# A change to a kernel

A Trainium2 kernel in Tile for eight cores. Each change is traced through the code before it is run; then its result is given, and at the end why.

## The inputs

From the reference program:

~~~python
D_MODEL = 1024
BATCH = 1
SEQ = 1024
DEPTH = 2
GRID_W = 64
CTX_LEN = 256
N_MIXERS = 2
MIXER_ATTN = 0
MIXER_POOL = 1
N_HEADS = 8
HEAD_DIM = 64
V_DIM = 2 * HEAD_DIM
QK_WIDTH = N_HEADS * 2 * HEAD_DIM
V_WIDTH = N_HEADS * V_DIM
ROPE_BASE = 10000.0
ROPE_PAIRS_PER_AXIS = HEAD_DIM // 4
POOL_WINDOWS = (2, 4, 8, 16)
N_POOL_GROUPS = len(POOL_WINDOWS)
POOL_GROUP = D_MODEL // N_POOL_GROUPS
D_FF = -(-8 * D_MODEL // (3 * 256)) * 256
Q_BLOCK = 128
ALPHA = (2.0 * DEPTH) ** 0.25
BETA = (8.0 * DEPTH) ** -0.25
LN_EPS = 1e-5
N_MOD = 6
N_ATTN_LAYERS = (DEPTH + 1) // 2
N_POOL_LAYERS = DEPTH // 2
kernel_name = "hybrid_diffattn_pool_dit_backbone"
_drawn_inputs = setup_float32
def setup_float32(seed: int = 0) -> dict:
    key = jax.random.key(0)
    ks = jax.random.split(key, 16)
    D = D_MODEL
    f32 = jnp.float32
    return {
        "x": jax.random.normal(ks[0], (BATCH, SEQ, D), f32),
        "c": jax.random.normal(ks[1], (BATCH, D), f32),
        "ctx": jax.random.normal(ks[2], (BATCH, CTX_LEN, D), f32),
        "c_ctx": jax.random.normal(ks[3], (D,), f32),
        "w_mod": jax.random.normal(ks[4], (DEPTH, D, N_MOD * D), f32) * (0.5 * D ** -0.5),
        "b_mod": jax.random.normal(ks[5], (DEPTH, N_MOD * D), f32) * 0.01,
        "ln_g": 1.0 + 0.02 * jax.random.normal(ks[6], (DEPTH, 2, D), f32),
        "ln_b": 0.02 * jax.random.normal(ks[7], (DEPTH, 2, D), f32),
        "attn_w_qkv": jax.random.normal(ks[8], (N_ATTN_LAYERS, D, QK_WIDTH + QK_WIDTH + V_WIDTH), f32) * D ** -0.5,
        "attn_lambda": 0.1 * jax.random.normal(ks[9], (N_ATTN_LAYERS, 4, HEAD_DIM), f32),
        "attn_subln_g": 1.0 + 0.02 * jax.random.normal(ks[10], (N_ATTN_LAYERS, V_DIM), f32),
        "attn_w_o": jax.random.normal(ks[11], (N_ATTN_LAYERS, V_WIDTH, D), f32) * (V_WIDTH ** -0.5 * BETA),
        "pool_w": jax.random.normal(ks[12], (N_POOL_LAYERS, N_POOL_GROUPS, POOL_GROUP, POOL_GROUP), f32) * (POOL_GROUP ** -0.5 * BETA),
        "pool_scale": 0.5 + 0.05 * jax.random.normal(ks[13], (N_POOL_LAYERS, D), f32),
        "ffn_w_in": jax.random.normal(ks[14], (DEPTH, D, 2 * D_FF), f32) * D ** -0.5,
        "ffn_w_out": jax.random.normal(ks[15], (DEPTH, D_FF, D), f32) * (D_FF ** -0.5 * BETA),
    }
def setup_float32(seed=0):
    import zlib
    import numpy as np
    out = dict(_drawn_inputs(seed))
    spreads = {}
    factors = {'ctx': 5.329, 'b_mod': 8.0, 'attn_lambda': 8.0, 'attn_subln_g': 33.722, 'pool_scale': 8.0}
    for name, (base, spread) in spreads.items():
        noise = np.random.default_rng([zlib.crc32(name.encode()), seed]).standard_normal(out[name].shape)
        drawn = base * np.exp(spread * noise) if base else spread * noise
        out[name] = __import__('jax').numpy.asarray(drawn.astype(out[name].dtype))
    for name, factor in factors.items():
        out[name] = (out[name] * factor).astype(out[name].dtype)
    return out
def setup_inputs():
    return {k: jnp.asarray(v).astype(jnp.bfloat16) for k, v in setup_float32(0).items()}
~~~

## The kernel

This version passes the check below. Parts that the changes do not touch are left out, as marked.

~~~python
import math
import ml_dtypes
import numpy as np
import concourse.bass as bass
from concourse import mybir
BF = mybir.dt.bfloat16
F32 = mybir.dt.float32
I32 = mybir.dt.int32
ACT = mybir.ActivationFunctionType
ALU = mybir.AluOpType
AX = mybir.AxisListType
GROUPS = [list(range(8))]
ALPHA = math.sqrt(2.0)
EPS = 1e-5
FSH = 352
FT = (0, 128, 224)
NT = (5, 3)
def input_shard_spec():
    ax = ("core_a", "core_b", "hbm")
    return {"w_mod": (None, ax, None), "c": (None, ax), "c_ctx": (ax,)}
def _bf(a):
    return np.ascontiguousarray(a).astype(ml_dtypes.bfloat16)
def _tables():
# ... lines 24 to 29 left out
    t["cos"] = _bf(np.tile(np.cos(ang), (4, 1)))
    t["sin"] = _bf(np.tile(np.sin(ang), (4, 1)))
    perm = np.zeros((128, 128))
# ... lines 33 to 57 left out
        cols = full[:, :, [r * 128 + q for q in d1rows]]
# ... lines 59 to 74 left out
def kernel(tc, ins, outs):
    nc = tc.nc
    T = {k: nc.inline_tensor(v, name="tbl_" + k) for k, v in _tables().items()}
    T = {k: v[:] for k, v in T.items()}
    ins = {k: v[:] for k, v in ins.items()}
    pid = nc.sync.partition_id()
    sy = nc.sync
    SYNC = mybir.DependencyInfo(mybir.DependencyClass.Sync, mybir.DependencyReason.DATA)
    chain = []
    def ld(out, in_):
        d = sy.dma_start(out=out, in_=in_)
        if len(chain) >= 4:
            tc.add_manual_dep(d.ins, chain[-4].ins.name, SYNC, reason="queue depth")
        chain.append(d)
    def lds(out, in_):
        sy.dma_start(out=out, in_=in_)
    def bcast(vec, n):
        return vec.unsqueeze(0).broadcast_to((128, n))
    with tc.sbuf_pool(name="cst", bufs=1) as P, tc.psum_pool(name="ps", bufs=1) as PS:
        def ps1(tag, shape, dt=F32, name="ps"):
            return PS.tile(shape, dt, name=name + tag, tag=tag, bufs=2)
        def ps2(shape, dt=F32, name="psz"):
            return PS.tile(shape, dt, name=name, tag="z", bufs=2)
        def zpair(name):
            return [ps2([128, 512], name=name) for _ in range(2)]
        win, wout = [], []
        def loadw(L, pool):
            wi = pool.tile([128, 2, 8, FSH], BF, name=f"win{L}")
# ... lines 103 to 106 left out
            w2 = pool.tile([128, 3, 1024], BF, name=f"wout{L}")
# ... lines 108 to 114 left out
        E = E_ctx.__enter__()
        wma = E.tile([128, 2048], BF, name="wma")
        cc2 = P.tile([128, 2], BF, name="cc2")
        nc.scalar.dma_start(out=cc2[:, 0:1], in_=ins["c"].rearrange("o d -> d o"))
        nc.scalar.dma_start(out=cc2[:, 1:2], in_=ins["c_ctx"].unsqueeze(1))
        ident = P.tile([128, 128], BF, name="ident")
        nc.scalar.dma_start(out=ident[:], in_=T["ident"][:, :])
        for i in range(2):
            ld(wma[:, i * 1024:(i + 1) * 1024], ins["w_mod"][0, :, i * 1024:(i + 1) * 1024])
        mhalf = P.tile([128, 1], F32, name="mhalf")
        nc.vector.memset(mhalf[:], -0.5)
        rows0 = E.tile([128, 128], BF, name="rows0")
        nc.vector.memset(rows0[:], 0.0)
        rows = E.tile([128, 128], BF, name="rows")
        nc.vector.memset(rows[:], 0.0)
        def ldrows(t, r0, n, src):
            lds(t[r0:r0 + n, :], src.rearrange("(a b) -> a b", b=128))
        ldrows(rows0, 0, 16, ins["b_mod"][0, 0:2048])
        wqkv = E.tile([128, 3, 8, 128], BF, name="wqkv")
        wq_src = ins["attn_w_qkv"][0].rearrange("(k p) c -> p k c", p=128)
        def ldqkv(i):
            for k in range(2):
                ld(wqkv[:, i, 4 * k:4 * k + 4, :], wq_src[:, 4 * k:4 * k + 4, bass.ds(pid * 128 + i * 1024, 128)])
        xs = E.tile([128, 8, 1024], BF, name="xs")
        xv = ins["x"].rearrange("o (j p) d -> p (o j) d", p=128)
        for q in range(8):
            ld(xs[:, q, :], xv[:, q, :])
        ldqkv(1)
        perm = E.tile([128, 128], BF, name="perm")
        lds(perm[:], T["perm"][:, :])
        ldqkv(0)
        cos = E.tile([128, 1024], BF, name="cos")
        ld(cos[:], T["cos"][:, :])
        sin = E.tile([128, 1024], BF, name="sin")
        ld(sin[:], T["sin"][:, :])
        ldqkv(2)
        cs = E.tile([128, 2, 1024], BF, name="cs")
        for q in range(2):
            ld(cs[:, q, :], ins["ctx"].rearrange("o (j p) d -> p (o j) d", p=128)[:, q, :])
        ldrows(rows, 16, 16, ins["b_mod"][0, 3072:5120])
        ldrows(rows, 32, 8, ins["b_mod"][1, 1024:2048])
        ldrows(rows, 40, 16, ins["b_mod"][1, 3072:5120])
        ldrows(rows, 56, 8, ins["ln_g"][0, 0])
        ldrows(rows, 64, 8, ins["ln_b"][0, 0])
        ldrows(rows, 72, 8, ins["ln_g"][0, 1])
        ldrows(rows, 80, 8, ins["ln_g"][1, 0])
        ldrows(rows, 88, 8, ins["ln_b"][1, 0])
        ldrows(rows, 96, 1, ins["attn_subln_g"][0])
        lamv = E.tile([128, 256], BF, name="lamv")
        lds(lamv[:], bcast(ins["attn_lambda"].flatten(), 256))
        gbias = E.tile([8, 512], BF, name="gbias")
        for i in range(4):
            o_ = 2048 + 3072 * (i % 2)
            lds(gbias[2 * i:2 * i + 2, :], ins["b_mod"][i // 2, o_:o_ + 1024].rearrange("(a b) -> a b", b=512))
        gsel = P.tile([64, 8, 128], BF, name="gsel")
        lds(gsel[:], T["gsel"].rearrange("p (j q) -> p j q", j=8))
        wmg = E.tile([128, 4, 1024], BF, name="wmg")
        for i in range(4):
            ld(wmg[:, i, :], ins["w_mod"][i // 2, :, 2048 + 3072 * (i % 2):3072 + 3072 * (i % 2)])
        wo = P.tile([128, 8, 1024], BF, name="wo")
        for h in range(4):
            ld(wo[:, h, :], ins["attn_w_o"][0].rearrange("(h e) d -> e h d", e=128)[:, h, :])
        wmb = E.tile([128, 5, 1024], BF, name="wmb")
# ... lines 178 to 182 left out
        xown = [P.tile([80, 1024], BF, name="xown0"), P.tile([48, 1024], BF, name="xown1")]
        ld(xown[0][:], ins["x"][0, bass.ds(pid * 128, 80), :])
        ld(xown[1][:], ins["x"][0, bass.ds(pid * 128 + 80, 48), :])
        loadw(0, P)
        def exchange(dst, src, **kw):
            with tc.collective(replica_groups=GROUPS, shared_outs=[dst], sems=1) as cc:
                (recv,) = cc.sems
                n = cc.remote_dma_broadcast_einops(dst, src, remote_sem=recv, **kw)
                cc.wait_inc(recv, n, acquire=[dst])
        scv = P.tile([128, 2], BF, name="scv")
        silu = nc.scalar.activation(scv[:], cc2[:], ACT.Silu)
        pm = ps1("S", [128, 32], name="pm")
        for j in range(16):
            nc.tensor.matmul(pm[:, 2 * j:2 * j + 2], wma[:, j * 128:(j + 1) * 128], scv[:], start=True, stop=True)
        mpart = E.tile([128, 32], F32, name="mpart")
        nc.vector.tensor_copy(mpart[:], pm[:])
        mall = E.tile([128, 8, 32], F32, name="mall")
        exchange(mall[:], mpart[:], repeat="R p c -> S p R c")
        pre = nc.scalar.preload_act_table_set("natural_log_exp_and_others")
        tc.add_manual_dep(pre.ins, silu.ins.name, mybir.DependencyInfo(mybir.DependencyClass.NoSync, mybir.DependencyReason.DATA), reason="table order")
        colp0 = ps1("S", [128, 128], BF, name="colp0")
        nc.tensor.transpose(colp0[:], rows0[:], ident[:])
        cols0 = P.tile([128, 16], F32, name="cols0")
        nc.vector.tensor_copy(cols0[:], colp0[:, 0:16])
        nc.vector.tensor_scalar(cols0[:, 8:16], cols0[:, 8:16], 1.0, None, op0=ALU.add)
        mod1 = P.tile([128, 16, 2], F32, name="mod1")
        nc.vector.tensor_reduce(out=mod1[:].rearrange("p a b -> p (a b)"), in_=mall[:].rearrange("p r c -> p c r"), axis=AX.X, op=ALU.add)
        nc.vector.tensor_tensor(mod1[:], mod1[:], cols0[:].unsqueeze(2).broadcast_to((128, 16, 2)), op=ALU.add)
        xT = E.tile([128, 8, 1024], BF, name="xT")
        cT = E.tile([128, 8, 256], BF, name="cT")
        bk = [ps2([128, 1024], BF, name="xz")[:] for _ in range(2)] + [ps1(tg, [128, 1024], BF, name="xb")[:] for tg in ("st", "st", "m", "m", "S", "S")]
        for j in range(8):
            for k in range(8):
                nc.tensor.transpose(bk[k][:, j * 128:(j + 1) * 128], xs[:, j, k * 128:(k + 1) * 128], ident[:])
        def modulate(o, i, k, v):
            if k % 2 == 0:
                nc.scalar.activation(o, i, ACT.Identity, bias=mod1[:, k, v:v + 1], scale=mod1[:, 8 + k, v:v + 1])
            else:
                nc.vector.tensor_scalar(o, i, mod1[:, 8 + k, v:v + 1], mod1[:, k, v:v + 1], op0=ALU.mult, op1=ALU.add)
        for k in range(8):
            modulate(xT[:, k, :].rearrange("p (t j a) -> p j t a", t=8, j=8), bk[k].rearrange("p (j t a) -> p j t a", j=8, t=8), k, 0)
        qA = P.tile([128, 1024], BF, name="qA")
        qB = P.tile([128, 1024], BF, name="qB")
        kA = P.tile([128, 1280], BF, name="kA")
        kB = P.tile([128, 1280], BF, name="kB")
# ... lines 228 to 231 left out
        vaug = P.tile([128, 10, 129], BF, name="vaug")
        nc.gpsimd.memset(vaug[:, :, 128:129], 1.0)
        def rope(i, halves, dstA, dstB):
            for k in range(8):
                for h in range(2):
                    nc.tensor.matmul(halves[h], wqkv[:, i, k, :], xT[:, k, h * 512:(h + 1) * 512], start=(k == 0), stop=(k == 7))
            raw = E.tile([128, 1024], BF, name="raw", tag="raw", bufs=2)
            t1 = E.tile([128, 1024], BF, name="t1", tag="t1", bufs=1)
            t2 = E.tile([128, 1024], BF, name="t2", tag="t2", bufs=1)
            for h in range(2):
                hs = slice(h * 512, (h + 1) * 512)
                nc.scalar.copy(raw[:, hs], halves[h])
            return raw, t1, t2, dstA, dstB
        def rope2(raw, t1, t2, dstA, dstB):
            for h in range(2):
                hs = slice(h * 512, (h + 1) * 512)
                pr = ps1("S", [128, 512], name="prps")
                nc.tensor.matmul(pr[:], perm[:], raw[:, hs], start=True, stop=True)
                nc.vector.tensor_tensor(t1[:, hs], raw[:, hs], cos[:, hs], op=ALU.mult)
                nc.vector.tensor_tensor(t2[:, hs], pr[:], sin[:, hs], op=ALU.mult)
                nc.vector.tensor_tensor(dstA[0:64, hs], t1[0:64, hs], t2[0:64, hs], op=ALU.add)
                nc.vector.tensor_tensor(dstB[64:128, hs], t1[64:128, hs], t2[64:128, hs], op=ALU.add)
        kz = zpair("kps")
        rk = rope(1, [kz[0][:], kz[1][:]], kA, kB)
        qz = [ps1("m", [128, 512], name="qps") for _ in range(2)]
        rq = rope(0, [qz[0][:], qz[1][:]], qA, qB)
        rope2(*rk)
        for kk in range(2):
            cb = ps1("st", [128, 4, 256], BF, name="cb")
            for k4 in range(4):
                for j in range(2):
                    nc.tensor.transpose(cb[:, k4, j * 128:(j + 1) * 128], cs[:, j, (kk * 4 + k4) * 128:(kk * 4 + k4 + 1) * 128], ident[:])
            for k4 in range(4):
                modulate(cT[:, kk * 4 + k4, :], cb[:, k4, :], kk * 4 + k4, 1)
        rope2(*rq)
        ps = ps1("m", [128, 256], name="kcps")
        for k in range(8):
            nc.tensor.matmul(ps[:], wqkv[:, 1, k, :], cT[:, k, :], start=(k == 0), stop=(k == 7))
        nc.scalar.copy(kA[0:64, 1024:1280], ps[0:64, :])
        nc.scalar.copy(kB[64:128, 1024:1280], ps[64:128, :])
        def vproj(t):
            ps = ps1("m", [128, 128], name="vps")
            for k in range(8):
                lhs = xT[:, k, t * 128:(t + 1) * 128] if t < 8 else cT[:, k, (t - 8) * 128:(t - 7) * 128]
                nc.tensor.matmul(ps[:], lhs, wqkv[:, 2, k, :], start=(k == 0), stop=(k == 7))
            nc.scalar.copy(vaug[:, t, 0:128], ps[:])
        gall = P.tile([64, 512], BF, name="gall")
        grow = P.tile([128, 4, 1024], BF, name="grow")
        def gates():
            scvz = E.tile([128, 8, 8], BF, name="scvz")
            nc.vector.memset(scvz[:], 0.0)
            nc.vector.tensor_copy(scvz[:].rearrange("p a b -> p (a b)")[:, 0:64:9], scv[:, 0:1].broadcast_to((128, 8)))
            pg = ps2([8, 512], name="pg")
            for j in range(8):
                nc.tensor.matmul(pg[:], scvz[:, j, :], wmg[:, j // 2, (j % 2) * 512:(j % 2 + 1) * 512], start=(j == 0), stop=(j == 7))
            gp = E.tile([8, 512], BF, name="gp")
            nc.vector.scalar_tensor_tensor(gp[:], gbias[:], 0.125, pg[:], op0=ALU.mult, op1=ALU.add)
            exchange(gall[:], gp[:], repeat="R p c -> S (R p) c")
        def gate_row(i):
            for h in range(2):
                pgb = ps2([128, 512], name="pgb")
                nc.tensor.matmul(pgb[:], gsel[:, 2 * i + h, :], gall[:], start=True, stop=True)
                nc.scalar.mul(grow[:, i, h * 512:(h + 1) * 512], pgb[:], 1.0 / ALPHA)
        def scale_wo():
            for h in (4, 5, 6, 7, 0, 1, 2, 3):
                if h >= 4:
                    for hh in range(2):
                        hs = slice(hh * 512, (hh + 1) * 512)
                        nc.gpsimd.tensor_tensor(wo[:, h, hs], wo[:, h, hs], grow[:, 0, hs], op=ALU.mult)
                else:
                    nc.vector.tensor_tensor(wo[:, h, :], wo[:, h, :], grow[:, 0, :], op=ALU.mult)
        lt = E.tile([128, 2, 64], F32, name="lt")
        lv = lamv[:].rearrange("p (a b e) -> p a b e", a=2, b=2)
        nc.vector.tensor_tensor(lt[:], lv[:, :, 0, :], lv[:, :, 1, :], op=ALU.mult)
        ls = P.tile([128, 2], F32, name="ls")
        nc.vector.tensor_reduce(out=ls[:], in_=lt[:], axis=AX.X, op=ALU.add)
        le = P.tile([128, 2], F32, name="le")
        nc.scalar.activation(le[:], ls[:], ACT.Exp)
        nlam = P.tile([128, 1], F32, name="nlam")
        nc.vector.tensor_tensor(nlam[:], le[:, 1:2], le[:, 0:1], op=ALU.subtract)
        nc.vector.tensor_scalar(nlam[:], nlam[:], -0.2, None, op0=ALU.add)
        mpart2 = P.tile([128, 40], F32, name="mpart2")
        mall2 = P.tile([128, 8, 40], F32, name="mall2")
        cols = P.tile([128, 128], F32, name="cols")
        subg = P.tile([128, 1], F32, name="subg")
        colp = ps1("m", [128, 128], BF, name="colp")
        nc.tensor.transpose(colp[:], rows[:], ident[:])
        nc.vector.tensor_copy(cols[:], colp[:])
        nc.vector.tensor_scalar(subg[:], cols[:, 96:97], 0.8, None, op0=ALU.mult)
        def mods():
            pm2 = ps2([128, 40], name="pm2")
            for j in range(40):
                nc.tensor.matmul(pm2[:, j:j + 1], wmb[:, j // 8, (j % 8) * 128:(j % 8 + 1) * 128], scv[:, 0:1], start=True, stop=True)
            nc.vector.tensor_copy(mpart2[:], pm2[:])
            exchange(mall2[:], mpart2[:], repeat="R p c -> S p R c")
        oT = [P.tile([128, 8, 16 * n], BF, name=f"oT{i}") for i, n in enumerate(NT)]
        oR = [P.tile([128, 8, 16 * n], BF, name=f"oR{i}") for i, n in enumerate(NT)]
        qs, ks = (qB, qA), (kB, kA)
        rsl = (slice(64, 128), slice(0, 64))
        row = (slice(0, 1), slice(64, 65))
        nms = []
        for t in range(3):
            nms.append(P.tile([128, 2, 64], BF, name=f"nm{t}"))
            nc.gpsimd.memset(nms[t][:], 0.0)
        epst = P.tile([128, 1], F32, name="epst")
        nc.vector.memset(epst[:], EPS)
        mxs, pts, avs, oos = {}, {}, {}, {}
        def score_slot(t, kk):
            qsl = slice(t * 128, (t + 1) * 128)
            if kk == 0:
                mxs[t] = P.tile([128, 2, 3], F32, name="mx", tag="mx", bufs=3)
            mx = mxs[t]
            if kk < 4:
                g, h = divmod(kk, 2)
                S = ps1("S", [128, 512], name="S")
                nc.tensor.matmul(S[:], qs[g][:, qsl], ks[g][:, h * 512:(h + 1) * 512], start=True, stop=True)
                nc.vector.tensor_reduce(out=mx[:, g, h:h + 1], in_=S[:], axis=AX.X, op=ALU.max)
            else:
                S = ps1("S", [128, 2, 256], name="S")
                for g in range(2):
                    nc.tensor.matmul(S[:, g, :], qs[g][:, qsl], ks[g][:, 1024:1280], start=True, stop=True)
                nc.vector.tensor_reduce(out=mx[:, :, 2], in_=S[:], axis=AX.X, op=ALU.max)
                nc.vector.tensor_reduce(out=nms[t % 3][:, :, 0:1], in_=mx[:], axis=AX.X, op=ALU.max, negate=True)
        def put_max(t):
            qsl = slice(t * 128, (t + 1) * 128)
            nmT = ps1("S", [128, 128], BF, name="nmT")
            nc.tensor.transpose(nmT[:], nms[t % 3][:].rearrange("p a b -> p (a b)"), ident[:])
            for g in range(2):
                nc.scalar.copy(qs[g][row[g], qsl], nmT[row[g], :])
        def prob_slot(t, kk):
            qsl = slice(t * 128, (t + 1) * 128)
            if kk == 0:
                pts[t] = P.tile([128, 20, 128], BF, name="pt", tag="pt", bufs=2)
            st = ps1("st", [128, 4, 128], name="st")
            for k4 in range(4):
                g, kt = divmod(kk * 4 + k4, 10)
                nc.tensor.matmul(st[:, k4, :], ks[g][:, kt * 128:(kt + 1) * 128], qs[g][:, qsl], start=True, stop=True)
            nc.scalar.activation(pts[t][:, 4 * kk:4 * kk + 4, :], st[:], ACT.Exp, scale=0.125)
        def mix_slot(t, kk):
            if kk == 0:
                avs[t] = ps1("m", [128, 512], name="av")
            av = avs[t][:, 0:258].rearrange("p (g e) -> p g e", g=2)
            for i in range(4 * kk, 4 * kk + 4):
                g, kt = divmod(i, 10)
                nc.tensor.matmul(av[:, g, :], pts[t][:, i, :], vaug[:, kt, :], start=(kt == 0), stop=(kt == 9))
        def finish_slot(t, kk):
            av = avs[t][:, 0:258].rearrange("p (g e) -> p g e", g=2)
            if kk == 0:
                rc = P.tile([128, 2], F32, name="rc", tag="rc", bufs=2)
                nc.vector.reciprocal(rc[:], av[:, :, 128])
                o1 = P.tile([128, 128], F32, name="o1", tag="o1", bufs=2)
                nc.vector.tensor_scalar(o1[:], av[:, 0, 0:128], rc[:, 0:1], nlam[:, 0:1], op0=ALU.mult, op1=ALU.mult)
                oos[t] = P.tile([128, 128], F32, name="oo", tag="oo", bufs=2)
                nc.vector.scalar_tensor_tensor(oos[t][:], av[:, 1, 0:128], rc[:, 1:2], o1[:], op0=ALU.mult, op1=ALU.add)
            elif kk == 1:
                sq = P.tile([128, 128], F32, name="sq", tag="sq", bufs=2)
                ss = P.tile([128, 1], F32, name="ss", tag="ss", bufs=2)
                nc.scalar.activation(sq[:], oos[t][:], ACT.Square, accum_out=ss[:])
                rs_ = P.tile([128, 1], F32, name="rs_", tag="rs_", bufs=2)
                nc.scalar.activation(rs_[:], ss[:], ACT.Ln, bias=epst[:, 0:1], scale=1.0 / 128)
                nc.scalar.activation(rs_[:], rs_[:], ACT.Exp, scale=-0.5)
                oos[t] = (oos[t], rs_)
            elif kk == 2:
                oo, rs_ = oos[t]
                on = P.tile([128, 128], BF, name="on", tag="on", bufs=2)
                nc.vector.tensor_scalar(on[:], oo[:], rs_[:, 0:1], None, op0=ALU.mult)
                oos[t] = on
            elif kk == 3:
                tp = avs[t][:, 384:448].bitcast(BF)
                nc.tensor.transpose(tp, oos[t][:], ident[:])
                ci, tt = (0, t) if t < 5 else (1, t - 5)
                nc.scalar.mul(oT[ci][:, :, tt * 16:(tt + 1) * 16], tp.rearrange("p (s a) -> p s a", s=8), subg[:, 0:1])
        def round_(t):
            for kk in range(5):
                if 0 <= t + 3 < 8:
                    score_slot(t + 3, kk)
                if 0 <= t - 1 < 8:
                    finish_slot(t - 1, kk)
                if 0 <= t + 1 < 8:
                    prob_slot(t + 1, kk)
                if kk == 2 and 0 <= t + 2 < 8:
                    put_max(t + 2)
                if 0 <= t < 8:
                    mix_slot(t, kk)
        def norm(z, n):
            st = P.tile([128, 2, 6], F32, name="bst", tag="bst", bufs=2)
            for h in range(2):
                nc.vector.bn_stats(st[0:n, h, :], z[h][0:n])
            mv = P.tile([128, 2], F32, name="mv", tag="mv", bufs=2)
            nc.vector.bn_aggr(mv[0:n], st[0:n].rearrange("p a b -> p (a b)"))
            rstd = P.tile([128, 1], F32, name="rstd", tag="rstd", bufs=2)
            vv = P.tile([128, 2], F32, name="vv", tag="vv", bufs=2)
            v, w = vv[0:n, 0:1], vv[0:n, 1:2]
            r = rstd[0:n]
            nc.vector.tensor_scalar(v, mv[0:n, 1:2], EPS / (ALPHA * ALPHA), 256.0, op0=ALU.add, op1=ALU.mult)
            nc.vector.tensor_scalar(r.bitcast(I32), v.bitcast(I32), -0.5, float(0x5F3759DF), op0=ALU.mult, op1=ALU.add)
            for c in (3.0, 12.0):
                nc.vector.scalar_tensor_tensor(w, r, v, r, op0=ALU.mult, op1=ALU.mult)
                nc.vector.scalar_tensor_tensor(r, w, -c, r, op0=ALU.add, op1=ALU.mult)
            nmr = P.tile([128, 1], F32, name="nmr", tag="nmr", bufs=2)
            nc.vector.scalar_tensor_tensor(nmr[0:n], mv[0:n, 0:1], -1.0, r, op0=ALU.mult, op1=ALU.mult)
            t = P.tile([128, 1024], BF, name="tn", tag="tn", bufs=3)
            nc.vector.tensor_scalar(t[0:n, 512:1024], z[1][0:n], mv[0:n, 0:1], r, op0=ALU.subtract, op1=ALU.mult)
            nc.scalar.activation(t[0:n, 0:512], z[0][0:n], ACT.Identity, bias=nmr[0:n, 0:1], scale=r)
            return t
        def affine(t, n, i, tag):
            x = P.tile([128, 1024], BF, name="x" + tag, tag="x" + tag, bufs=1)
            nc.vector.tensor_tensor(x[0:n], t[0:n], lnrow[0:n, 0, i, :], op=ALU.mult)
            nc.vector.tensor_tensor(x[0:n], x[0:n], lnrow[0:n, 1, i, :], op=ALU.add)
            return x
        def spread(L, ci, t, n):
            tp = [ps2([128, 4, n], BF, name="ftp") for _ in range(2)]
            for k in (0, 4, 1, 5, 2, 6, 3, 7):
                nc.tensor.transpose(tp[k // 4][:, k % 4, :], t[0:n, k * 128:(k + 1) * 128], ident[0:n, 0:n])
            hs = P.tile([128, 8, 80], BF, name="hs", tag="hs", bufs=2)
            hv = hs[:].rearrange("p k r -> p (k r)")[:, 0:8 * n]
            h3 = hv.rearrange("p (k r) -> p k r", k=8)
            for k in range(4):
                nc.scalar.activation(h3[:, k, :], tp[0][:, k, :], ACT.Identity, bias=Bc[L][:, k:k + 1], scale=Gc[L][:, k:k + 1])
                nc.vector.tensor_scalar(h3[:, 4 + k, :], tp[1][:, k, :], Gc[L][:, k + 4:k + 5], Bc[L][:, k + 4:k + 5], op0=ALU.mult, op1=ALU.add)
            h = Lt.tile([128, 8, 8, n], BF, name="hT", tag=f"hT{ci}", bufs=1)
            exchange(h[:].rearrange("p r k c -> p r (k c)"), hv, repeat="R p c -> S p R c")
            return h
        def ffn(L, ci, hT, nt, b0, b1, part):
            n = (b1 - b0) * 16
            hid = Lt.tile([128, 3, 4, 8, 16], BF, name="hid", tag="hid", bufs=2)
            for f, f0 in enumerate(FT):
# ... lines 459 to 462 left out
                sg = Lt.tile([128, 8, 64], BF, name="sg", tag="sg", bufs=2)
# ... lines 464 to 475 left out
        def new_part(ci, nt):
            return Lt.tile([128, nt, 1024], BF, name="part", tag=f"part{ci}", bufs=1)
        def scatter(ci, nt, part):
            rs = Lt.tile([128, nt, 1024], BF, name="rs", tag=f"rs{ci}", bufs=1)
            exchange(rs[:].rearrange("p b c -> p (b c)"), part[:].rearrange("p b c -> p (b c)"), rearrange="R (S a) c -> S (R a) c")
            return rs
        def gather_sum(rs, nt, resid):
            n = nt * 16
            z = zpair("zf")
            for h in range(2):
                hsl = slice(h * 512, (h + 1) * 512)
                for b in range(nt):
                    nc.tensor.matmul(z[h][0:n], rsum[:, b, 0:n], rs[:, b, hsl], start=(b == 0), stop=False)
                nc.tensor.matmul(z[h][0:n], ident[0:n, 0:n], resid[0:n, hsl], start=False, stop=True)
            return z
        def oproj(ci):
            n = NT[ci] * 16
            z = zpair("zo")
            for h in range(2):
                hsl = slice(h * 512, (h + 1) * 512)
                for hd in range(8):
                    nc.tensor.matmul(z[h][0:n], oR[ci][:, hd, :], wo[:, hd, hsl], start=(hd == 0), stop=False)
                nc.tensor.matmul(z[h][0:n], ident[0:n, 0:n], xown[ci][:, hsl], start=False, stop=True)
            return z
        Gc, Bc, Gps = [], [], []
        def columns():
            mod2 = P.tile([128, 40], F32, name="mod2")
            nc.vector.tensor_reduce(out=mod2[:], in_=mall2[:].rearrange("p r c -> p c r"), axis=AX.X, op=ALU.add)
            nc.vector.tensor_tensor(mod2[:], mod2[:], cols[:, 16:56], op=ALU.add)
            for L in range(2):
                sh = mod2[:, 0:8] if L == 0 else mod2[:, 24:32]
                sc = mod2[:, 8:16] if L == 0 else mod2[:, 32:40]
                g = cols[:, 56:64] if L == 0 else cols[:, 80:88]
                b = cols[:, 64:72] if L == 0 else cols[:, 88:96]
                G = P.tile([128, 8], F32, name=f"G{L}")
                B = P.tile([128, 8], F32, name=f"B{L}")
                nc.vector.scalar_tensor_tensor(G[:], sc, 1.0, g, op0=ALU.add, op1=ALU.mult)
                nc.vector.scalar_tensor_tensor(B[:], sc, 1.0, b, op0=ALU.add, op1=ALU.mult)
                nc.vector.tensor_tensor(B[:], B[:], sh, op=ALU.add)
                Gc.append(G)
                Bc.append(B)
            Gp = P.tile([128, 8], F32, name="Gp")
            nc.vector.scalar_tensor_tensor(Gp[:], mod2[:, 16:24], 1.0, cols[:, 72:80], op0=ALU.add, op1=ALU.mult)
            Gps.append(Gp)
        def pool_proj(terms, resid):
            pl = [ps2([128, 4, 64], name="pl") for _ in range(2)]
            for k in (0, 4, 1, 5, 2, 6, 3, 7):
                for i, (src, n, mat) in enumerate(terms):
                    nc.tensor.matmul(pl[k // 4][:, k % 4, :], src[0:n, k * 128:(k + 1) * 128], mat(k // 2), start=(i == 0), stop=(i == len(terms) - 1))
            plT = P.tile([128, 8, 64], BF, name="plT", tag="plT", bufs=1)
            for k in range(4):
                nc.scalar.mul(plT[:, k, :], pl[0][:, k, :], Gps[0][:, k:k + 1])
                nc.vector.tensor_scalar(plT[:, 4 + k, :], pl[1][:, k, :], Gps[0][:, k + 4:k + 5], None, op0=ALU.mult)
            z = zpair("zp")
            for g in range(4):
                gsl = slice(g * 256, (g + 1) * 256)
                zg = z[g // 2][0:64, (g % 2) * 256:(g % 2 + 1) * 256]
                for k in range(2):
                    nc.tensor.matmul(zg, plT[:, 2 * g + k, :], wpool[:, 2 * g + k, :], start=(k == 0), stop=False)
                for i, (lhs, src, n) in enumerate(resid):
                    nc.tensor.matmul(zg, lhs, src[0:n, gsl], start=False, stop=(i == len(resid) - 1))
            return z
        def final(rs, x, segs, tags):
            t4 = norm(gather_sum(rs, 4, x), 64)
            y = Lt.tile([64, 1024], BF, name="y", tag="y", bufs=1)
            for h in range(2):
                hsl = slice(h * 512, (h + 1) * 512)
                nc.vector.tensor_tensor(y[:, hsl], t4[0:64, hsl], lnrow[0:64, 0, 3, hsl], op=ALU.mult)
                nc.vector.tensor_tensor(y[:, hsl], y[:, hsl], lnrow[0:64, 1, 3, hsl], op=ALU.add)
                fin = Lt.tile([64, 8, 512], BF, name="fin", tag=tags[h], bufs=1)
                exchange(fin[:], y[:, hsl], repeat="R p c -> S p R c")
                ov = outs[0][0].rearrange("(r q) d -> q r d", r=8)
                for p0, p1, q0 in segs:
                    sy.dma_start(out=ov[q0:q0 + p1 - p0, :, hsl], in_=fin[p0:p1])
        for t in range(10):
            vproj(t)
        gates()
        mods()
        gate_row(0)
        scale_wo()
        columns()
        gate_row(1)
        order = {mybir.EngineType.PE, mybir.EngineType.Activation, mybir.EngineType.DVE}
        with tc.manual_schedule(engines=order):
            for t in range(-3, 6):
                round_(t)
        exchange(oR[0][:], oT[0][:], rearrange="R p S r -> S p R r")
        E_ctx.__exit__(None, None, None)
        L_ctx = tc.tile_pool(name="late", bufs=1, reuse_waits="tile")
        Lt = L_ctx.__enter__()
        lnrow = Lt.tile([128, 2, 4, 1024], BF, name="lnrow")
        for i, nm in enumerate(("ln_g", "ln_b")):
            for L in range(2):
                ld(lnrow[:, i, 2 * L:2 * L + 2, :], bcast(ins[nm][L].flatten(), 2048).rearrange("p (a b) -> p a b", a=2))
        rsum = Lt.tile([128, 5, 80], BF, name="rsum")
        ld(rsum[:], T["rsum"].rearrange("p (b s) -> p b s", b=5))
        with tc.manual_schedule(engines=order):
            round_(6)
            z = oproj(0)
            round_(7)
            t1a = norm(z, 80)
            round_(8)
            h0 = spread(0, 0, t1a, 80)
        exchange(oR[1][:], oT[1][:], rearrange="R p S r -> S p R r")
        x1 = [affine(t1a, 80, 0, "a")]
        p0 = new_part(0, 5)
# ... lines 582 to 588 left out
        pd0 = Lt.tile([80, 384], BF, name="pd0")
        ld(pd0[:], T["pd0"][:, :])
        pd1 = Lt.tile([128, 4, 256], BF, name="pd1")
        ld(pd1[:], T["pd1"][bass.ds(pid, 1), :, :].rearrange("o p (m s) -> p (o m) s", m=4))
        wpool = Lt.tile([128, 8, 256], BF, name="wpool")
        ld(wpool[:], ins["pool_w"][0].rearrange("g (k p) o -> p (g k) o", p=128))
        pscale = Lt.tile([128, 1024], BF, name="pscale", tag="y", bufs=1)
# ... lines 596 to 603 left out
        hA = Lt.tile([64, 1024], BF, name="hA")
# ... lines 605 to 613 left out
        hB = Lt.tile([64, 1024], BF, name="hB")
        exchange(hB[:], t2b[40:48, :], repeat="R p c -> S (R p) c")
        x2b = affine(t2b, 48, 1, "d")
        def m1(i, n):
            return lambda w: pd1[0:n, i, w * 64:(w + 1) * 64]
# ... lines 619 to 624 left out
        r0 = scatter(0, 4, q0)
# ... lines 626 to 633 left out
~~~

## The check

Each version is built for the chip and then run in the instruction-level simulator with its race detector on. The run must end, and the outputs must be finite and agree with the reference within bounds. A version can fail by a data race, a semaphore race, a deadlock, NaN or inf, wrong values, a read of memory that it has not written, or a refusal by the build. The simulator fills memory that was never written with NaN and refuses most reads of bytes that still belong to an earlier tile. Tile gives a tile its slot at its first write; tiles of one tag take their slots in the order in which the code first writes them, while other ready work may be reordered; a deadlock over slots is found when the kernel is built.

## Change 1, to the kernel above

~~~diff
--- before.py
+++ after.py
@@ -123,13 +123,11 @@
             ld(wma[:, i * 1024:(i + 1) * 1024], ins["w_mod"][0, :, i * 1024:(i + 1) * 1024])
         mhalf = P.tile([128, 1], F32, name="mhalf")
         nc.vector.memset(mhalf[:], -0.5)
-        rows0 = E.tile([128, 128], BF, name="rows0")
-        nc.vector.memset(rows0[:], 0.0)
-        rows = E.tile([128, 128], BF, name="rows")
-        nc.vector.memset(rows[:], 0.0)
-        def ldrows(t, r0, n, src):
-            lds(t[r0:r0 + n, :], src.rearrange("(a b) -> a b", b=128))
-        ldrows(rows0, 0, 16, ins["b_mod"][0, 0:2048])
+        rowsa = E.tile([128, 128], BF, name="rowsa")
+        nc.vector.memset(rowsa[:], 0.0)
+        rowsb = E.tile([128, 128], BF, name="rowsb")
+        nc.vector.memset(rowsb[:], 0.0)
+        lds(rowsa[0:96, :], ins["b_mod"].rearrange("l (a b) -> (l a) b", b=128))
         wqkv = E.tile([128, 3, 8, 128], BF, name="wqkv")
         wq_src = ins["attn_w_qkv"][0].rearrange("(k p) c -> p k c", p=128)
         def ldqkv(i):
@@ -147,19 +145,13 @@
         ld(cos[:], T["cos"][:, :])
         sin = E.tile([128, 1024], BF, name="sin")
         ld(sin[:], T["sin"][:, :])
-        ldqkv(2)
         cs = E.tile([128, 2, 1024], BF, name="cs")
         for q in range(2):
             ld(cs[:, q, :], ins["ctx"].rearrange("o (j p) d -> p (o j) d", p=128)[:, q, :])
-        ldrows(rows, 16, 16, ins["b_mod"][0, 3072:5120])
-        ldrows(rows, 32, 8, ins["b_mod"][1, 1024:2048])
-        ldrows(rows, 40, 16, ins["b_mod"][1, 3072:5120])
-        ldrows(rows, 56, 8, ins["ln_g"][0, 0])
-        ldrows(rows, 64, 8, ins["ln_b"][0, 0])
-        ldrows(rows, 72, 8, ins["ln_g"][0, 1])
-        ldrows(rows, 80, 8, ins["ln_g"][1, 0])
-        ldrows(rows, 88, 8, ins["ln_b"][1, 0])
-        ldrows(rows, 96, 1, ins["attn_subln_g"][0])
+        ldqkv(2)
+        lds(rowsb[0:32, :], ins["ln_g"].rearrange("l j (a b) -> (l j a) b", b=128))
+        lds(rowsb[32:64, :], ins["ln_b"].rearrange("l j (a b) -> (l j a) b", b=128))
+        lds(rowsb[64:65, :], ins["attn_subln_g"])
         lamv = E.tile([128, 256], BF, name="lamv")
         lds(lamv[:], bcast(ins["attn_lambda"].flatten(), 256))
         gbias = E.tile([8, 512], BF, name="gbias")
@@ -200,11 +192,13 @@
         exchange(mall[:], mpart[:], repeat="R p c -> S p R c")
         pre = nc.scalar.preload_act_table_set("natural_log_exp_and_others")
         tc.add_manual_dep(pre.ins, silu.ins.name, mybir.DependencyInfo(mybir.DependencyClass.NoSync, mybir.DependencyReason.DATA), reason="table order")
+        cola = P.tile([128, 96], F32, name="cola")
         colp0 = ps1("S", [128, 128], BF, name="colp0")
-        nc.tensor.transpose(colp0[:], rows0[:], ident[:])
+        nc.tensor.transpose(colp0[:], rowsa[:], ident[:])
+        nc.vector.tensor_copy(cola[:], colp0[:, 0:96])
         cols0 = P.tile([128, 16], F32, name="cols0")
-        nc.vector.tensor_copy(cols0[:], colp0[:, 0:16])
-        nc.vector.tensor_scalar(cols0[:, 8:16], cols0[:, 8:16], 1.0, None, op0=ALU.add)
+        nc.vector.tensor_copy(cols0[:, 0:8], cola[:, 0:8])
+        nc.vector.tensor_scalar(cols0[:, 8:16], cola[:, 8:16], 1.0, None, op0=ALU.add)
         mod1 = P.tile([128, 16, 2], F32, name="mod1")
         nc.vector.tensor_reduce(out=mod1[:].rearrange("p a b -> p (a b)"), in_=mall[:].rearrange("p r c -> p c r"), axis=AX.X, op=ALU.add)
         nc.vector.tensor_tensor(mod1[:], mod1[:], cols0[:].unsqueeze(2).broadcast_to((128, 16, 2)), op=ALU.add)
@@ -242,33 +236,29 @@
                 hs = slice(h * 512, (h + 1) * 512)
                 nc.scalar.copy(raw[:, hs], halves[h])
             return raw, t1, t2, dstA, dstB
-        def rope2(raw, t1, t2, dstA, dstB):
-            for h in range(2):
-                hs = slice(h * 512, (h + 1) * 512)
-                pr = ps1("S", [128, 512], name="prps")
-                nc.tensor.matmul(pr[:], perm[:], raw[:, hs], start=True, stop=True)
-                nc.vector.tensor_tensor(t1[:, hs], raw[:, hs], cos[:, hs], op=ALU.mult)
-                nc.vector.tensor_tensor(t2[:, hs], pr[:], sin[:, hs], op=ALU.mult)
-                nc.vector.tensor_tensor(dstA[0:64, hs], t1[0:64, hs], t2[0:64, hs], op=ALU.add)
-                nc.vector.tensor_tensor(dstB[64:128, hs], t1[64:128, hs], t2[64:128, hs], op=ALU.add)
-        kz = zpair("kps")
-        rk = rope(1, [kz[0][:], kz[1][:]], kA, kB)
-        qz = [ps1("m", [128, 512], name="qps") for _ in range(2)]
-        rq = rope(0, [qz[0][:], qz[1][:]], qA, qB)
-        rope2(*rk)
-        for kk in range(2):
+        def rope_half(r, h):
+            raw, t1, t2, dstA, dstB = r
+            hs = slice(h * 512, (h + 1) * 512)
+            pr = ps1("S", [128, 512], name="prps")
+            nc.tensor.matmul(pr[:], perm[:], raw[:, hs], start=True, stop=True)
+            nc.vector.tensor_tensor(t1[:, hs], raw[:, hs], cos[:, hs], op=ALU.mult)
+            nc.vector.tensor_tensor(t2[:, hs], pr[:], sin[:, hs], op=ALU.mult)
+            nc.vector.tensor_tensor(dstA[0:64, hs], t1[0:64, hs], t2[0:64, hs], op=ALU.add)
+            nc.vector.tensor_tensor(dstB[64:128, hs], t1[64:128, hs], t2[64:128, hs], op=ALU.add)
+        def ctx_half(kk):
             cb = ps1("st", [128, 4, 256], BF, name="cb")
             for k4 in range(4):
                 for j in range(2):
                     nc.tensor.transpose(cb[:, k4, j * 128:(j + 1) * 128], cs[:, j, (kk * 4 + k4) * 128:(kk * 4 + k4 + 1) * 128], ident[:])
             for k4 in range(4):
-                modulate(cT[:, kk * 4 + k4, :], cb[:, k4, :], kk * 4 + k4, 1)
-        rope2(*rq)
-        ps = ps1("m", [128, 256], name="kcps")
-        for k in range(8):
-            nc.tensor.matmul(ps[:], wqkv[:, 1, k, :], cT[:, k, :], start=(k == 0), stop=(k == 7))
-        nc.scalar.copy(kA[0:64, 1024:1280], ps[0:64, :])
-        nc.scalar.copy(kB[64:128, 1024:1280], ps[64:128, :])
+                k = kk * 4 + k4
+                nc.scalar.activation(cT[:, k, :], cb[:, k4, :], ACT.Identity, bias=mod1[:, k, 1:2], scale=mod1[:, 8 + k, 1:2])
+        def kctx():
+            ps = ps1("m", [128, 256], name="kcps")
+            for k in range(8):
+                nc.tensor.matmul(ps[:], wqkv[:, 1, k, :], cT[:, k, :], start=(k == 0), stop=(k == 7))
+            nc.scalar.copy(kA[0:64, 1024:1280], ps[0:64, :])
+            nc.scalar.copy(kB[64:128, 1024:1280], ps[64:128, :])
         def vproj(t):
             ps = ps1("m", [128, 128], name="vps")
             for k in range(8):
@@ -293,31 +283,30 @@
                 nc.tensor.matmul(pgb[:], gsel[:, 2 * i + h, :], gall[:], start=True, stop=True)
                 nc.scalar.mul(grow[:, i, h * 512:(h + 1) * 512], pgb[:], 1.0 / ALPHA)
         def scale_wo():
-            for h in (4, 5, 6, 7, 0, 1, 2, 3):
-                if h >= 4:
-                    for hh in range(2):
-                        hs = slice(hh * 512, (hh + 1) * 512)
-                        nc.gpsimd.tensor_tensor(wo[:, h, hs], wo[:, h, hs], grow[:, 0, hs], op=ALU.mult)
-                else:
-                    nc.vector.tensor_tensor(wo[:, h, :], wo[:, h, :], grow[:, 0, :], op=ALU.mult)
-        lt = E.tile([128, 2, 64], F32, name="lt")
-        lv = lamv[:].rearrange("p (a b e) -> p a b e", a=2, b=2)
-        nc.vector.tensor_tensor(lt[:], lv[:, :, 0, :], lv[:, :, 1, :], op=ALU.mult)
-        ls = P.tile([128, 2], F32, name="ls")
-        nc.vector.tensor_reduce(out=ls[:], in_=lt[:], axis=AX.X, op=ALU.add)
-        le = P.tile([128, 2], F32, name="le")
-        nc.scalar.activation(le[:], ls[:], ACT.Exp)
+            for h in range(8):
+                for hh in range(2):
+                    hs = slice(hh * 512, (hh + 1) * 512)
+                    nc.gpsimd.tensor_tensor(wo[:, h, hs], wo[:, h, hs], grow[:, 0, hs], op=ALU.mult)
         nlam = P.tile([128, 1], F32, name="nlam")
-        nc.vector.tensor_tensor(nlam[:], le[:, 1:2], le[:, 0:1], op=ALU.subtract)
-        nc.vector.tensor_scalar(nlam[:], nlam[:], -0.2, None, op0=ALU.add)
+        def lambdas():
+            lt = E.tile([128, 2, 64], F32, name="lt")
+            lv = lamv[:].rearrange("p (a b e) -> p a b e", a=2, b=2)
+            nc.vector.tensor_tensor(lt[:], lv[:, :, 0, :], lv[:, :, 1, :], op=ALU.mult)
+            ls = P.tile([128, 2], F32, name="ls")
+            nc.vector.tensor_reduce(out=ls[:], in_=lt[:], axis=AX.X, op=ALU.add)
+            le = P.tile([128, 2], F32, name="le")
+            nc.scalar.activation(le[:], ls[:], ACT.Exp)
+            nc.vector.tensor_tensor(nlam[:], le[:, 1:2], le[:, 0:1], op=ALU.subtract)
+            nc.vector.tensor_scalar(nlam[:], nlam[:], -0.2, None, op0=ALU.add)
         mpart2 = P.tile([128, 40], F32, name="mpart2")
         mall2 = P.tile([128, 8, 40], F32, name="mall2")
-        cols = P.tile([128, 128], F32, name="cols")
+        colb = P.tile([128, 72], F32, name="colb")
         subg = P.tile([128, 1], F32, name="subg")
-        colp = ps1("m", [128, 128], BF, name="colp")
-        nc.tensor.transpose(colp[:], rows[:], ident[:])
-        nc.vector.tensor_copy(cols[:], colp[:])
-        nc.vector.tensor_scalar(subg[:], cols[:, 96:97], 0.8, None, op0=ALU.mult)
+        def row_cols():
+            colp = ps1("m", [128, 128], BF, name="colp")
+            nc.tensor.transpose(colp[:], rowsb[:], ident[:])
+            nc.vector.tensor_copy(colb[:], colp[:, 0:72])
+            nc.vector.tensor_scalar(subg[:], colb[:, 64:65], 0.8, None, op0=ALU.mult)
         def mods():
             pm2 = ps2([128, 40], name="pm2")
             for j in range(40):
@@ -354,7 +343,7 @@
                 nc.vector.tensor_reduce(out=nms[t % 3][:, :, 0:1], in_=mx[:], axis=AX.X, op=ALU.max, negate=True)
         def put_max(t):
             qsl = slice(t * 128, (t + 1) * 128)
-            nmT = ps1("S", [128, 128], BF, name="nmT")
+            nmT = ps2([128, 128], BF, name="nmT")
             nc.tensor.transpose(nmT[:], nms[t % 3][:].rearrange("p a b -> p (a b)"), ident[:])
             for g in range(2):
                 nc.scalar.copy(qs[g][row[g], qsl], nmT[row[g], :])
@@ -377,42 +366,55 @@
         def finish_slot(t, kk):
             av = avs[t][:, 0:258].rearrange("p (g e) -> p g e", g=2)
             if kk == 0:
-                rc = P.tile([128, 2], F32, name="rc", tag="rc", bufs=2)
-                nc.vector.reciprocal(rc[:], av[:, :, 128])
+                rc = P.tile([128, 3], F32, name="rc", tag="rc", bufs=2)
+                nc.vector.reciprocal(rc[:, 0:2], av[:, :, 128])
+                oos[t] = rc
+            elif kk == 1:
+                rc = oos[t]
+                nc.vector.tensor_tensor(rc[:, 2:3], rc[:, 0:1], nlam[:, 0:1], op=ALU.mult)
                 o1 = P.tile([128, 128], F32, name="o1", tag="o1", bufs=2)
-                nc.vector.tensor_scalar(o1[:], av[:, 0, 0:128], rc[:, 0:1], nlam[:, 0:1], op0=ALU.mult, op1=ALU.mult)
-                oos[t] = P.tile([128, 128], F32, name="oo", tag="oo", bufs=2)
-                nc.vector.scalar_tensor_tensor(oos[t][:], av[:, 1, 0:128], rc[:, 1:2], o1[:], op0=ALU.mult, op1=ALU.add)
-            elif kk == 1:
+                nc.scalar.mul(o1[:], av[:, 0, 0:128], rc[:, 2:3])
+                oos[t] = rc, o1
+            elif kk == 2:
+                rc, o1 = oos[t]
+                oo = P.tile([128, 128], F32, name="oo", tag="oo", bufs=2)
+                nc.vector.scalar_tensor_tensor(oo[:], av[:, 1, 0:128], rc[:, 1:2], o1[:], op0=ALU.mult, op1=ALU.add)
                 sq = P.tile([128, 128], F32, name="sq", tag="sq", bufs=2)
                 ss = P.tile([128, 1], F32, name="ss", tag="ss", bufs=2)
-                nc.scalar.activation(sq[:], oos[t][:], ACT.Square, accum_out=ss[:])
+                nc.scalar.activation(sq[:], oo[:], ACT.Square, accum_out=ss[:])
+                oos[t] = oo, ss
+            elif kk == 3:
+                oo, ss = oos[t]
                 rs_ = P.tile([128, 1], F32, name="rs_", tag="rs_", bufs=2)
                 nc.scalar.activation(rs_[:], ss[:], ACT.Ln, bias=epst[:, 0:1], scale=1.0 / 128)
                 nc.scalar.activation(rs_[:], rs_[:], ACT.Exp, scale=-0.5)
-                oos[t] = (oos[t], rs_)
-            elif kk == 2:
+                oos[t] = oo, rs_
+            elif kk == 4:
                 oo, rs_ = oos[t]
                 on = P.tile([128, 128], BF, name="on", tag="on", bufs=2)
                 nc.vector.tensor_scalar(on[:], oo[:], rs_[:, 0:1], None, op0=ALU.mult)
                 oos[t] = on
-            elif kk == 3:
-                tp = avs[t][:, 384:448].bitcast(BF)
-                nc.tensor.transpose(tp, oos[t][:], ident[:])
+            elif kk == 5:
+                tp = ps2([128, 128], BF, name="tp") if t < 6 else ps1("S", [128, 128], BF, name="tp")
+                nc.tensor.transpose(tp[:], oos[t][:], ident[:])
                 ci, tt = (0, t) if t < 5 else (1, t - 5)
-                nc.scalar.mul(oT[ci][:, :, tt * 16:(tt + 1) * 16], tp.rearrange("p (s a) -> p s a", s=8), subg[:, 0:1])
-        def round_(t):
+                nc.scalar.mul(oT[ci][:, :, tt * 16:(tt + 1) * 16], tp[:].rearrange("p (s a) -> p s a", s=8), subg[:, 0:1])
+        def round_(t, extra={}):
             for kk in range(5):
                 if 0 <= t + 3 < 8:
                     score_slot(t + 3, kk)
+                if 0 <= t + 1 < 8:
+                    prob_slot(t + 1, kk)
+                if kk == 0 and 0 <= t - 2 < 8 and t != 6:
+                    finish_slot(t - 2, 5)
                 if 0 <= t - 1 < 8:
                     finish_slot(t - 1, kk)
-                if 0 <= t + 1 < 8:
-                    prob_slot(t + 1, kk)
-                if kk == 2 and 0 <= t + 2 < 8:
+                if kk == 1 and 0 <= t + 2 < 8:
                     put_max(t + 2)
                 if 0 <= t < 8:
                     mix_slot(t, kk)
+                if kk in extra:
+                    extra[kk]()
         def norm(z, n):
             st = P.tile([128, 2, 6], F32, name="bst", tag="bst", bufs=2)
             for h in range(2):
@@ -501,12 +503,13 @@
         def columns():
             mod2 = P.tile([128, 40], F32, name="mod2")
             nc.vector.tensor_reduce(out=mod2[:], in_=mall2[:].rearrange("p r c -> p c r"), axis=AX.X, op=ALU.add)
-            nc.vector.tensor_tensor(mod2[:], mod2[:], cols[:, 16:56], op=ALU.add)
+            for a, b, c in ((0, 16, 24), (16, 24, 56), (24, 40, 72)):
+                nc.vector.tensor_tensor(mod2[:, a:b], mod2[:, a:b], cola[:, c:c + b - a], op=ALU.add)
             for L in range(2):
                 sh = mod2[:, 0:8] if L == 0 else mod2[:, 24:32]
                 sc = mod2[:, 8:16] if L == 0 else mod2[:, 32:40]
-                g = cols[:, 56:64] if L == 0 else cols[:, 80:88]
-                b = cols[:, 64:72] if L == 0 else cols[:, 88:96]
+                g = colb[:, 16 * L:16 * L + 8]
+                b = colb[:, 32 + 16 * L:40 + 16 * L]
                 G = P.tile([128, 8], F32, name=f"G{L}")
                 B = P.tile([128, 8], F32, name=f"B{L}")
                 nc.vector.scalar_tensor_tensor(G[:], sc, 1.0, g, op0=ALU.add, op1=ALU.mult)
@@ -515,7 +518,7 @@
                 Gc.append(G)
                 Bc.append(B)
             Gp = P.tile([128, 8], F32, name="Gp")
-            nc.vector.scalar_tensor_tensor(Gp[:], mod2[:, 16:24], 1.0, cols[:, 72:80], op0=ALU.add, op1=ALU.mult)
+            nc.vector.scalar_tensor_tensor(Gp[:], mod2[:, 16:24], 1.0, colb[:, 8:16], op0=ALU.add, op1=ALU.mult)
             Gps.append(Gp)
         def pool_proj(terms, resid):
             pl = [ps2([128, 4, 64], name="pl") for _ in range(2)]
@@ -547,18 +550,33 @@
                 ov = outs[0][0].rearrange("(r q) d -> q r d", r=8)
                 for p0, p1, q0 in segs:
                     sy.dma_start(out=ov[q0:q0 + p1 - p0, :, hsl], in_=fin[p0:p1])
-        for t in range(10):
-            vproj(t)
-        gates()
-        mods()
-        gate_row(0)
-        scale_wo()
-        columns()
-        gate_row(1)
         order = {mybir.EngineType.PE, mybir.EngineType.Activation, mybir.EngineType.DVE}
         with tc.manual_schedule(engines=order):
-            for t in range(-3, 6):
-                round_(t)
+            kz = zpair("kps")
+            rk = rope(1, [kz[0][:], kz[1][:]], kA, kB)
+            qz = [ps1("m", [128, 512], name="qps") for _ in range(2)]
+            rq = rope(0, [qz[0][:], qz[1][:]], qA, qB)
+            rope_half(rk, 0)
+            rope_half(rk, 1)
+            ctx_half(0)
+            rope_half(rq, 0)
+            ctx_half(1)
+            kctx()
+            def both(*fs):
+                return lambda: [f() for f in fs]
+            def v(t):
+                return lambda: vproj(t)
+            round_(-3, {0: v(0), 1: v(1), 2: both(v(2), lambda: rope_half(rq, 1)), 3: both(row_cols, v(3))})
+            round_(-2, {0: lambdas, 1: v(4), 2: v(5), 3: v(6), 4: gates})
+            round_(-1, {0: v(7), 1: v(8), 2: v(9)})
+            round_(0, {2: mods, 4: lambda: gate_row(0)})
+            scale_wo()
+            round_(1)
+            round_(2, {2: columns})
+            round_(3, {4: lambda: gate_row(1)})
+            round_(4)
+            round_(5)
+            finish_slot(4, 5)
         exchange(oR[0][:], oT[0][:], rearrange="R p S r -> S p R r")
         E_ctx.__exit__(None, None, None)
         L_ctx = tc.tile_pool(name="late", bufs=1, reuse_waits="tile")
@@ -575,6 +593,7 @@
             round_(7)
             t1a = norm(z, 80)
             round_(8)
+            finish_slot(7, 5)
             h0 = spread(0, 0, t1a, 80)
         exchange(oR[1][:], oT[1][:], rearrange="R p S r -> S p R r")
         x1 = [affine(t1a, 80, 0, "a")]
~~~

### Trace

1. Hunks in order.
 - rows/rows0 become rowsa [128,128] (96 rows of `b_mod`) and rowsb (32 rows of `ln_g`, 32 of `ln_b`, 1 of subln).
 - `ldqkv(2)` moves after the `cs` loads.
 - cola [128,96] F32 is new, and cols0 is filled from it.
 - `rope2` becomes `rope_half`, and the inline context code becomes `ctx_half` and `kctx`; the context modulate runs on ScalarE only.
 - `scale_wo` is all GpSimd. `lambdas` and `row_cols` become functions, and colb [128,72] replaces cols.
 - `put_max`: nmT moves from tag S to tag z.
 - `finish_slot` is restaged over kk 0..5. `tp` leaves the av bank and takes tag z for t < 6, else tag S.
 - `round_` gains `extra`, a deferred `finish_slot(t - 2, 5)` with `t != 6`, and `put_max` at kk 1.
 - `columns` reads cola and colb.
 - The prologue enters the manual schedule, with extras in rounds -3 to 3. `finish_slot(4, 5)` follows round 5, and `finish_slot(7, 5)` follows round 8.

2. Do the new row indices match? `b_mod` has 6144/128 = 48 rows per layer. Layer 0 columns 3072:5120 are rows 24..39, layer 1 1024:2048 are rows 56..63, and layer 1 3072:5120 are rows 72..87. `((0, 16, 24), (16, 24, 56), (24, 40, 72))` reads exactly those. In colb, ln_g[0,0] is 0:8, ln_g[0,1] is 8:16, ln_g[1,0] is 16:24; ln_b starts at 32. `colb[:, 16 * L:16 * L + 8]`, `colb[:, 32 + 16 * L:40 + 16 * L]` and `colb[:, 8:16]` agree. subg reads column 64, the subln row. Values close here; rows not loaded are zero from the memsets.

3. Are the moved values written before their reads? colb and subg are written by `row_cols` in round -3, and their first readers are `columns` in round 2 and `finish_slot(0, 5)` in round 2. nlam is written by `lambdas` in round -2; its first read is `finish_slot(0, 1)` in round 1. vaug tiles 0..9 come from `v(0)`..`v(9)` in rounds -3 to -1; `mix_slot(0, 0)` is in round 0. gall is sent in round -2 and read by `gate_row(0)` in round 0. mall2 is sent in round 0 and read in round 2. Each writer precedes its reader.

4. Does `score_slot(0, ...)` in round -3 read query columns not yet roped? `rope_half(rq, 1)` runs only at kk 2 of round -3. Slots for t = 0..3 use columns 0:512, which `rope_half(rq, 0)` wrote. Column 512 is first needed by t = 4 in round 1. Keys 0:1024 come from both halves of rk and 1024:1280 from `kctx()`, all earlier. Closed.

5. Single-buffer tags t1 and t2: rk's are last read in `rope_half(rk, 1)`; rq's are first written in `rope_half(rq, 0)`, later. No inversion. Tag m: vproj, colp and kcps are each evacuated by a copy before two more are needed; av for t is last read at kk 2 of round t + 1, and av for t + 2 is first written in round t + 2. That holds with two slots.

6. Engine rules: GpSimd multiplies wo by grow, both SBUF. ScalarE reads PSUM av into SBUF with `scale` a [128,1] operand. VectorE's `scalar_tensor_tensor` has one PSUM tensor input (`av[:, 1, ...]`) and o1 in SBUF. The tp transpose writes bf16 into PSUM with unit step and even length. All legal.

7. Tag z has two slots (`bufs=2`). Writers early on: kps pair; nmT(0) at round -2; pg; nmT(1); nmT(2); pm2; the pgb pair of `gate_row(0)`; nmT(3); tp(0) at round 2 kk 0; and so on. Each is read out by an instruction issued beside it. Through round 5 and `finish_slot(4, 5)`, no z tile is held across a round. Question: what of rounds 6 and 7, with `z = oproj(0)` live in round 7?

8. Which tp falls there? Round 6 skips its deferred call by `t != 6`; t - 2 = 4 was already done. Round 7 kk 0 meets `if kk == 0 and 0 <= t - 2 < 8 and t != 6`, so `finish_slot(5, 5)` runs. There `tp = ps2([128, 128], BF, name="tp") if t < 6` with t = 5 selects tag z. Round 8 has t = 6, which selects S, and `finish_slot(7, 5)` also selects S.

9. State of tag z at that point: code order is `round_(6)`, `z = oproj(0)`, `round_(7)`, `t1a = norm(z, 80)`. `oproj` calls `zpair("zo")`, two [128,512] F32 tiles of 2 KiB, filling both slots with PE writes that precede round 7. Their readers are all in `norm`: `bn_stats` on both, the VectorE `tensor_scalar` from z[1], and the ScalarE `activation` from z[0]. So tp(5) is a third z tile while both slots are held.

10. Can `norm` run ahead and free a slot? The block is `tc.manual_schedule(engines=order)` with PE, Activation and DVE, so these engines keep code order. On ScalarE, `nc.scalar.mul(oT[ci]...)` of `finish_slot(5, 5)` reads tp and stands before everything later in round 7, and before norm's activation on z[0]. So z[0]'s slot cannot be freed before tp is written.

11. Does z[1]'s slot come free instead? Its last reader is VectorE, after round 7's VectorE work. That includes `finish_slot(6, 2)`, whose `scalar_tensor_tensor` reads o1. o1 is written by `nc.scalar.mul(o1[:], ...)` in `finish_slot(6, 1)`, behind the blocked ScalarE multiply. Also norm's `tensor_scalar` follows that VectorE instruction. So VectorE stalls as well and z[1] is not freed.

12. The cycle: transpose into tp(5) waits for a z slot; both z slots wait for norm; norm waits on VectorE and ScalarE order; both wait on the ScalarE read of tp(5). The Trainium skill states that ScalarE and VectorE queues are strict FIFO, so nothing overtakes on the chip either. Before the change, tp lay in `avs[t][:, 384:448]` and round 7 took no z tile.

13. Remaining places: `spread` takes two z tiles after norm; tags S in round 8 have no score tiles competing. The left-out lines of `loadw` and `ffn` do not enter the cycle.

14. Weighing: the indices, values and operands close. The slot cycle on tag z in round 7 is independent of timing, since it follows from code order on three ordered engines and from two slots. A slot deadlock is found at build, before any value could be compared. The forecast is a deadlock, with the only doubt being how strictly the manual schedule holds code order.

Verdict before the run: it deadlocks (chance of passing: 6 in 100).

### Result

The version deadlocked.

~~~text
concourse.bass_interp.DeadlockException: Deadlock detected!
Tile tp_1386 (needed by I-1387, InstMatmult from kernel.py::399) is waiting for a slot of tag 'z' of pool 'ps' (bufs=2); all of that tag's slots are held by zo_1366, zo_1367.
If the tiles on a line above must be live at the same time, raise bufs= for their tag or give some of them another tag.
Core 0, ins I-1388, InstActivation from kernel.py::401 deadlocked waiting for instruction I-1387, InstMatmult from kernel.py::399 to complete in instruction I-1388
Core 0, ins I-1392, InstMatmult from kernel.py::365 deadlocked waiting for instruction I-1387, InstMatmult from kernel.py::399 to start in instruction I-1392
Core 0, ins I-1393, InstMatmult from kernel.py::365 deadlocked waiting for instruction I-1392, InstMatmult from kernel.py::365 to start in instruction I-1393
Core 0, ins I-1394, InstMatmult from kernel.py::365 deadlocked waiting for instruction I-1393, InstMatmult from kernel.py::365 to start in instruction I-1394
Core 0, ins I-1398, InstActivation from kernel.py::376 deadlocked waiting for instruction I-1388, InstActivation from kernel.py::401 to start in instruction I-1398
Core 0, ins I-1402, InstMatmult from kernel.py::365 deadlocked waiting for instruction I-1401, InstMatmult from /opt
~~~

## Trying a fix

Steps 8 to 12 found this fault. `tp_1386` is tp(5), wanted by the transpose I-1387; `zo_1366` and `zo_1367` are the pair of `oproj(0)`. I-1388 is the blocked multiply out of tp, and I-1398 the `o1` multiply behind it. The message is cut at I-1401.

~~~diff
--- before.py
+++ after.py
@@ -396,5 +396,5 @@
                 oos[t] = on
             elif kk == 5:
-                tp = ps2([128, 128], BF, name="tp") if t < 6 else ps1("S", [128, 128], BF, name="tp")
+                tp = ps2([128, 128], BF, name="tp") if t < 5 else ps1("S", [128, 128], BF, name="tp")
                 nc.tensor.transpose(tp[:], oos[t][:], ident[:])
                 ci, tt = (0, t) if t < 5 else (1, t - 5)
~~~

With t = 5 on tag S, round 7 takes no z tile, so `norm` can read and free both zo tiles. The last score tiles on S belong to t = 7 and are reduced in round 4, so two S slots are free for tp(5), tp(6) and tp(7). tp(4) uses z before `oproj(0)`. PSUM space is unchanged. The remaining risk is a second fault, in values or in left-out lines, that the deadlock hid. Chance of passing: 88 in 100.

The patched version passed the check.

The run confirms that tag S takes tp(5) without a deadlock or a second fault, and that the outputs stay within bounds; the patched version was not run on a chip. The patch cures the fault for the check, since round 7 asks for no z tile while the zo pair is live. Its only new waits are those for slots of tag S: tp(7), the third tile there after tp(5) and tp(6), waits for the reader of tp(5), which stands earlier in code order.

## Why change 1 failed

The rule that decides the case is that a tile waits for a free slot of its tag, and a slot comes free only after its holder's last use, here the last reader. `ps2` gives tag z `bufs=2`, and `tc.manual_schedule(engines=order)` keeps the readers in `norm` behind round 7. Before the change tp lay in the bank that av already held, so round 7 asked for no z slot.

On a chip. The build stops while the instructions are being ordered, so no program exists and nothing reaches a chip.

The trace in hindsight. The forecast was right. Steps 8 and 9 decided it: tp(5) selects tag z in round 7 while the zo pair holds both slots. Steps 10 and 11 hold as well. The failing result settles the doubt left in step 14: the manual schedule did hold code order on these engines. The passing run of the patched version bears out that the indices, values and engine rules closed in steps 2 to 6 hid no second fault.

To carry over. When a deferred stage gets a PSUM tile on a shared tag inside a manually ordered block, list which tiles of that tag are live at each deferred call, down to the last rounds. With two slots held by a pair whose last readers come later in engine order than the third tile's reader, that third tile closes a cycle.
